# A change to a kernel

A Trainium2 kernel in raw Bass. Each change is traced through the code before it is run; then its result is given, and at the end why.

## The inputs

From the reference program:

~~~python
D_MODEL = 1024
BATCH = 1
SEQ = 256
DEPTH = 2
GRID_W = 64
CTX_LEN = 256
EPS = 1e-6
MLSTM_HEADS = 8
MLSTM_DQK = 64
MLSTM_DV = 64
MLSTM_CONV = 3
MLSTM_CHUNK = 64
DIFF_HEADS = 4
DIFF_DQK = 64
DIFF_DV = 128
ROPE_BASE = 10000.0
Q_BLOCK = 128
CONV_WIDTH = 31
D_FF = 2816
N_EXPERTS = 8
TOP_K = 2
D_FF_EXPERT = 2816
MOE_BLOCK = 128
MQK = MLSTM_HEADS * MLSTM_DQK
MV = MLSTM_HEADS * MLSTM_DV
MG = 4 * MLSTM_HEADS
DQK = DIFF_HEADS * 2 * DIFF_DQK
DVW = DIFF_HEADS * DIFF_DV
OFF_MQ = 0
OFF_MK = OFF_MQ + MQK
OFF_MV = OFF_MK + MQK
OFF_MO = OFF_MV + MV
OFF_MG = OFF_MO + MV
OFF_DQ = OFF_MG + MG
OFF_DK = OFF_DQ + DQK
OFF_DV = OFF_DK + DQK
IN0_WIDTH = OFF_DV + DVW
MIX0_WIDTH = MV + DVW
F32 = jnp.float32
CHUNK = 64
N_MIXERS = 2
MIX_WIDTH = D_MODEL // 2
SGU_CHUNK = 128
SGU_HEADS = 4
SGU_HEAD_DIM = MIX_WIDTH // SGU_HEADS
CONV_WIDTH_2 = 3
N_MEM = 256
XA_HEADS = 4
XA_HEAD_DIM = MIX_WIDTH // XA_HEADS
N_EXPERTS_2 = 16
N_GROUPS = 4
GROUP_SIZE = N_EXPERTS_2 // N_GROUPS
def setup_inputs(seed=0):
    out = dict(first_inputs(seed))
    for name, value in second_inputs(seed + 1).items():
        if name != "x":
            out[name + "_2"] = value
    return out
def setup_inputs(seed=0):
    import zlib
    import numpy as np
    out = dict(_drawn_inputs(seed))
    spreads = {}
    factors = {'sgu_ln_g_2': 5.386, 'sgu_ln_b_2': 15.381, 'sgu_b_2': 8.0}
    for name, (base, spread) in spreads.items():
        noise = np.random.default_rng([zlib.crc32(name.encode()), seed]).standard_normal(out[name].shape)
        drawn = base * np.exp(spread * noise) if base else spread * noise
        out[name] = jnp.asarray(drawn.astype(out[name].dtype))
    for name, factor in factors.items():
        out[name] = (out[name] * factor).astype(out[name].dtype)
    return out
~~~

## The kernel

This version passes the check below. Parts that the changes do not touch are left out, as marked.

~~~python
from contextlib import ExitStack
import numpy as np
import concourse.bass as bass
from concourse import mybir
P = 128
F32 = mybir.dt.float32
ALU = mybir.AluOpType
ACT = mybir.ActivationFunctionType
AX = mybir.AxisListType
D = 1024
KC = D // P
T = 256
TT = T // P
# ... lines 14 to 16 left out
FSTEP = 256
# ... lines 18 to 25 left out
XH = 4
TAPS = 31
# ... lines 28 to 31 left out
GR = 40
CAP = 96
LAG = 3
RING = 4
QUAD = 32
NBANK = 4
class Moe:
# ... lines 39 to 43 left out
        self.before = {}
# ... lines 45 to 52 left out
    def pieces(self, r):
        return [divmod(4 * r + g, 3) for g in range(4)]
    def home(self, i, c):
        return divmod(3 * i + c, 4)
# ... lines 57 to 69 left out
for _name in MOE1.counts():
    for _i, _m in enumerate(MOES):
        _m.before[_name] = sum(o.counts()[_name] for o in MOES[:_i])
def plan_stream():
# ... lines 74 to 77 left out
    g_at, pos, filled = {}, 0, [0] * RING
    def put(name):
        nonlocal pos
        s = pos % RING
        g_at[name] = (s, filled[s])
        filled[s] += 1
        pos += 1
    def blocks_follow():
        nonlocal pos
        pos += -pos % RING
# ... lines 88 to 94 stand in the diff
        put(n)
    blocks_follow()
# ... lines 97 to 108 stand in the diff
NFILL = len(FILL)
SLOTS = 2 * DH + MH
def fills_at(i):
    return FILL[NFILL * i // SLOTS:NFILL * (i + 1) // SLOTS] if 0 <= i < SLOTS else []
def lagged(chunks):
    out = []
    for i, f in enumerate(chunks):
        out += [f] + ([f"{chunks[i - 1]}T"] if i else [])
    return out + [f"{chunks[-1]}T"]
def plan_banks():
    names = [f"mod0_{c}" for c in range(4)] + [f"mod0_{c}T" for c in range(4)]
    names += ["dq0", "dq1", "dk0", "dk1", "dkc0", "dkc1", "dv0", "dv1", "dvc0", "dvc1", "ig", "fg"]
    names += ["mk0", "mk1", "mkc0", "mkc1", "mq0", "mq1"]
    names += ["mv0", "mv1", "mvc0", "mvc1", "mo0", "mo1", "dqT0", "dqT1", "dkT0", "dkT1", "gT"]
    for i in range(SLOTS + 2):
        names += fills_at(i) + [f"{f}T" for f in fills_at(i - 2)]
# ... lines 125 to 134 stand in the diff
    names += [f"zb{n}{j}" for n in range(4) for j in range(2)]
    names += [f"woB{n}{t}" for n in range(2) for t in range(TT)] + ["rtB", "posB"]
    return {n: (i % NBANK, i // NBANK) for i, n in enumerate(names)}
def two_blocks(nc, A, out):
    g_at = plan_stream()
    bank_of = plan_banks()
    with ExitStack() as ctx:
# ... lines 142 to 144 left out
        def sem(name):
            if name not in sems:
                sems[name] = ctx.enter_context(nc.semaphore(name))
            return sems[name]
# ... lines 149 to 152 left out
        XN = sb("XN", [P, TT, D])
        TOK = sb("TOK", [P, TT, D])
        wide = sb("wide", [P, 8 * D])
        T2 = sb("T2", [P, KC, T])
        RB = sb("RB", [P, 2, NCH])
        CB = sb("CB", [P, KC, P])
        ident = sb("ident", [P, P])
        def carve(region, at, *shape):
            n = int(np.prod(shape))
            v = region[:, at:at + n]
            if len(shape) == 1:
                return v
            names = "abcd"[:len(shape)]
            spec = " ".join(names)
            return v.rearrange(f"p ({spec}) -> p {spec}", **{names[i]: shape[i] for i in range(len(shape))})
        GP = carve(wide, 0, 2, D)
        T1 = carve(wide, 2 * D, KC, T)
        RS = carve(wide, 4 * D, 4, D)
        pack = T2[:, :, :].rearrange("p k t -> p (k t)")[:, 0:4 * P].rearrange("p (a n) -> p a n", a=4)
        PCOL = sb("PCOL", [P, 4, P])
# ... lines 173 to 178 left out
        sm = sb("sm", [P, 512])
        gbias = sb("gbias", [GR, 2])
# ... lines 181 to 193 left out
        H = sb("H", [P, 2, FSTEP])
# ... lines 195 to 203 left out
        WDs = (carve(arena, 3104, 2, 896), carve(T1[:, :, :].rearrange("p k t -> p (k t)"), 0, 2, 896))
# ... lines 205 to 211 left out
        T2f = T2[:, :, :].rearrange("p k t -> p (k t)")
        SEL = carve(T2f, 0, 2 * MH, P)
        XNf = XN[:, :, :].rearrange("p t n -> p (t n)")
# ... lines 215 to 220 left out
        gG = H[0:GR, :, :].rearrange("p a n -> p (a n)")
        nM = HT[0:GR, 0, :, :].rearrange("p a n -> p (a n)")
        gE = HT[0:GR, 1, :, :].rearrange("p a n -> p (a n)")
        WG = carve(RSf, 3104, KC, 2, GR)
        rope = carve(RSf, 2048, TT, 2, 64)
        lamv = carve(RSf, 2304, 4, DQ)
# ... lines 227 to 232 stand in the diff
        PMG = arena[:, 4096:4096 + 1536]
        HQ = carve(RB[:, :, :].rearrange("p a n -> p (a n)"), 0, 4, 2, P)
        YS = carve(T2f, 0, D)
        PMS = carve(T2f, D, 2, 2 * P)
        PTM = carve(T2f, D + 4 * P, 4, P)
# ... lines 238 to 242 left out
        first_parts = carve(T1[:, :, :].rearrange("p k t -> p (k t)"), 0, 4, NCH)
# ... lines 244 to 249 left out
        memT = T1
        kmT = carve(arena, 0, 2, XH, T)
        vm = carve(arena, 2048, 2, 2, NCH)
# ... lines 253 to 271 left out
        for i, n in enumerate(["mq", "mk", "mv", "mo"]):
            wsrc[n] = chunk(win, i * NCH)
        wsrc["gates"] = chunk(win, 2048, 32)
        for i, n in enumerate(["dq", "dk", "dv"]):
            wsrc[n] = chunk(win, 2080 + i * NCH)
        for c in range(2):
# ... lines 278 to 281 left out
            for l in range(2):
                wsrc[f"kv{l}_{c}"] = chunk(A["w_kv_2"][l], c * NCH)
# ... lines 284 to 291 left out
        for c in range(2):
            last_output.update({f"wo{c}": f"wo{c}1", f"pa{c}": f"pa{c}1", f"pg{c}": f"pg{c}1", f"pw2_{c}": f"pw2{c}1",
                                f"woA{c}": f"woA{c}1", f"woB{c}": f"woB{c}1", f"kv{c}_0": f"kv{c}k1", f"kv{c}_1": f"kv{c}v1"})
# ... lines 295 to 298 left out
        def wait_output(eng, name):
            b, n = bank_of[name]
# ... lines 301 to 327 left out
        def _(sp):
# ... lines 329 to 342 left out
            sp.dma_start(pack[0:TAPS * KC - P, 3, :], dw[P:TAPS * KC, :]).then_inc(sem("packed"), 16)
# ... lines 344 to 350 left out
            def load(name):
# ... lines 352 to 354 left out
                sp.dma_start(ring[:, s, :, 0:w], wsrc[name]).then_inc(sem(f"chunk_in{s}"), 16)
                holder[s] = name
            def dense_loads(w1, w3, w2):
                for st in range(NSTEP):
# ... lines 359 to 364 left out
                    for i, w in enumerate((w1, w3)):
# ... lines 366 to 372 left out
            def expert_loads(m, w1, w3, w2, updated):
                def columns(i):
                    b, q = divmod(i, m.steps)
                    e, st = divmod(q, m.halves)
                    return b * m.experts + e, slice(st * FSTEP, (st + 1) * FSTEP)
                def up(i):
# ... lines 379 to 384 left out
                    for h, w in enumerate((w1, w3)):
# ... lines 386 to 407 left out
            def second_loads(m, w1, w3, w2):
                with sp.If(spilled(sp, m) > 0):
                    with sp.Fori(0, m.bins) as b:
                        for r in range(2):
                            with sp.Fori(0, m.steps // unrolled(m)) as c:
                                for h in range(unrolled(m)):
                                    f = bass.ds(c * FSTEP, FSTEP) if m is MOE1 else slice(h * FSTEP, (h + 1) * FSTEP)
                                    sp.wait_ge(sem(f"baton{m.name}"), baton_at(m, b, r, c, h))
                                    for i, w in enumerate((w1, w3)):
# ... lines 417 to 422 left out
            load("mod0_0")
            sp.dma_start(X[:, :, :], A["x"][0].rearrange("(t p) d -> p t d", p=P)).then_inc(sem("x_loaded"), 16)
            load("mod0_1")
            sp.dma_start(TOK[:, :, :], A["ctx"][0].rearrange("(t p) d -> p t d", p=P)).then_inc(sem("ctx_loaded"), 16)
            for n in ["mod0_2", "mod0_3", "dq", "dk", "dv", "gates", "mk", "mq", "mv", "mo"] + FILL + GAP1 + ["wo0", "wo1"] + GAP2:
# ... lines 428 to 434 stand in the diff
            for n in ["za0", "za1", "za2", "woA0", "woA1"]:
                load(n)
            for l, m in ((0, MOEA), (1, MOEB)):
                expert_loads(m, lambda e: A["w_gate_2"][l, e], lambda e: A["w_up_2"][l, e], lambda e: A["w_down_2"][l, e], 5 + 2 * l)
                second_loads(m, lambda b, c: A["w_gate_2"][l, b * GS + c], lambda b, c: A["w_up_2"][l, b * GS + c],
# ... lines 440 to 447 left out
        def _(pool):
            cnt = {}
            def step(ins, name="pool_step"):
                cnt[name] = cnt.get(name, 0) + 1
                ins.then_inc(sem(name), 1)
                pool.wait_ge(sem(name), cnt[name])
            step(pool.memset(ident[:, :], 0.0))
            step(pool.affine_select(out=ident[:, :], in_=ident[:, :], compare_op=ALU.not_equal, fill=1.0, base=0,
# ... lines 456 to 460 left out
            step(pool.memset(gbias[:, :], 0.0))
            for d in range(2):
                for w in range(2):
                    pool.dma_start(gbias[32 * d:32 * d + 8, w:w + 1],
                                   A["l0_mlstm_gate_b"][16 * d + 8 * w:16 * d + 8 * w + 8].rearrange("(n a) -> n a", a=1)
                                   ).then_inc(sem("consts_in"), 16)
            for i, n in enumerate(("l0_lambda_q1", "l0_lambda_k1", "l0_lambda_q2", "l0_lambda_k2")):
# ... lines 468 to 508 left out
            pool.wait_ge(sem("x_updated"), 2)
            step(pool.memset(hT[:, :, 0:TAPS // 2], 0.0), "margins")
            step(pool.memset(hT[:, :, T + TAPS // 2:], 0.0), "margins")
            gate_rows(LATE + GAP5[:1])
            last = int(GAP5[1][5:])
# ... lines 514 to 533 stand in the diff
                                    pattern=[[1, P]], channel_multiplier=-1))
            iota = lambda dst, base, *pattern: pool.iota(dst, pattern=[list(q) for q in pattern], base=base, channel_multiplier=0,
                                                         allow_small_or_imprecise_dtypes=True)
            iota(slots2, CAP, (P, 2), (1, P))
            iota(chunks, 0, (0, 2), (1, CAP))
# ... lines 539 to 549 left out
        def _(pe):
            def bank_for(name):
                b, n = bank_of[name]
                if n:
                    pe.wait_ge(sem(f"bank_read{b}"), n)
                return banks[b]
            def filled(ins, name):
                ins.then_inc(sem(f"bank_ready{bank_of[name][0]}"), 1)
            seen = [0] * RING
            def chunk_in(name):
                s, _ = g_at[name]
                seen[s] += 1
                pe.wait_ge(sem(f"chunk_in{s}"), 16 * seen[s])
                return ring[:, s, :, :]
            turn = [0]
            def operand_chunk(k, fresh):
                if fresh and k % 2 == 0:
                    pe.wait_ge(sem("turned_read"), 4 * (turn[0] - 1) + k // 2 + 1)
            def tok_unit(name, src, t, w, n=NCH, lo=0, fresh=False):
                o = bank_for(name)
                for k in range(KC):
                    operand_chunk(k, fresh)
                    m = pe.matmul(o[:, lo:lo + n], src[:, k, t * P:(t + 1) * P], w[:, k, 0:n], start=k == 0, stop=k == KC - 1)
                filled(m, name)
                return m
            def feat_unit(name, src, j, w, fresh=False):
                o = bank_for(name)
                for i in range(2):
                    for k in range(KC):
                        operand_chunk(k, fresh and i == 0)
                        m = pe.matmul(o[:, i * T:(i + 1) * T], w[:, k, (2 * j + i) * P:(2 * j + i + 1) * P], src[:, k, :],
                                      start=k == 0, stop=k == KC - 1)
                filled(m, name)
                return m
            def mod_job(name):
                w = chunk_in(name)
                o = bank_for(name)
# ... lines 587 to 590 left out
                filled(m, name)
            def mod_turn(name):
                c = int(name[5:])
                i = MODS.index(name)
                o = bank_for(f"{name}T")
# ... lines 596 to 600 left out
                else:
                    for j in range(4):
                        m = pe.transpose(o[:, j * P:(j + 1) * P], src[:, j * P:(j + 1) * P], ident[:, :])
                filled(m, f"{name}T")
            def mod_jobs(chunks):
                for i, f in enumerate(chunks):
# ... lines 607 to 610 left out
            def first_mod_turn(c):
                o = bank_for(f"mod0_{c}T")
                for j in range(4):
                    m = pe.transpose(o[:, j * P:(j + 1) * P], first_parts[:, c, j * P:(j + 1) * P], ident[:, :])
                filled(m, f"mod0_{c}T")
            def turn_job(src, back=False):
                for b in range(4):
                    if turn[0]:
                        pe.wait_ge(sem("turned_read"), 4 * (turn[0] - 1) + b + 1)
                    for i in range(4):
# ... lines 621 to 628 stand in the diff
                            k, t = 2 * b + i // 2, i % 2
                            m = pe.transpose(banks[4 + b][:, i * P:(i + 1) * P], src[:, t, k * P:(k + 1) * P], ident[:, :])
                    m.then_inc(sem("turned"), 1)
                turn[0] += 1
            def wait_operand(n):
                pe.wait_ge(sem("operand_ready"), n)
            pe.wait_ge(sem("ident_made"), 1)
            pe.wait_ge(sem("packed"), 16 * 15)
            for i, n in enumerate((P, 80, P, TAPS * KC - P)):
                m = pe.transpose(banks[7][:, i * P:i * P + n], pack[0:n, i, :], ident[0:n, 0:n])
# ... lines 639 to 651 left out
            w = chunk_in("dq")
            for t in range(TT):
                tok_unit(f"dq{t}", T1, t, w)
            w = chunk_in("dk")
            for t in range(TT):
                tok_unit(f"dk{t}", T1, t, w)
            for j in range(2):
                feat_unit(f"dkc{j}", T2, j, w, fresh=j == 0)
            w = chunk_in("dv")
            for t in range(TT):
                tok_unit(f"dv{t}", T1, t, w)
            for t in range(TT):
                tok_unit(f"dvc{t}", T2, t, w)
            chunk_in("gates")
            pe.wait_ge(sem("gate_weights"), 1)
            for i, name in enumerate(("ig", "fg")):
                o = bank_for(name)
                for j, src in enumerate((T2, T1)):
                    for k in range(KC):
                        m = pe.matmul(o[0:GR, j * T:(j + 1) * T], WG[:, k, i, :], src[:, k, :], start=k == 0, stop=k == KC - 1)
                filled(m, name)
            w = chunk_in("mk")
            for j in range(2):
                feat_unit(f"mk{j}", T1, j, w)
            for j in range(2):
                feat_unit(f"mkc{j}", T2, j, w)
            w = chunk_in("mq")
            for j in range(2):
                feat_unit(f"mq{j}", T1, j, w)
            w = chunk_in("mv")
            for t in range(TT):
                tok_unit(f"mv{t}", T1, t, w)
            for t in range(TT):
                tok_unit(f"mvc{t}", T2, t, w)
            w = chunk_in("mo")
            for t in range(TT):
                m = tok_unit(f"mo{t}", T1, t, w)
            for i, n in enumerate("qk"):
                pe.wait_ge(sem("rotated"), i + 1)
                for b in range(2):
                    o = bank_for(f"d{n}T{b}")
                    for j in range(2):
                        for t in range(TT):
                            c = 2 * b + j
                            m = pe.transpose(o[:, j * T + t * P:j * T + (t + 1) * P],
                                             XN[:, t, i * NCH + c * P:i * NCH + (c + 1) * P], ident[:, :])
                    filled(m, f"d{n}T{b}")
            pe.wait_ge(sem("gate_rows"), 1)
            o = bank_for("gT")
            for s in range(4):
                pe.transpose(o[:, s * GR:(s + 1) * GR], gG[:, s * P:(s + 1) * P], ident[0:GR, 0:GR])
            for t in range(TT):
                m = pe.transpose(o[:, (4 + t) * GR:(5 + t) * GR], gE[:, t * P:(t + 1) * P], ident[0:GR, 0:GR])
            filled(m, "gT")
            pe.wait_ge(sem("diff_operands"), 1)
            def diff_scores(u):
                h, t = divmod(u, TT)
# ... lines 709 to 714 left out
            def diff_turn(u):
# ... lines 716 to 718 left out
                for s in range(4):
                    m = pe.transpose(banks[6][:, s * P:(s + 1) * P], PR[:, u % 2, s * P:(s + 1) * P], ident[:, :])
                m.then_inc(sem("diff_turned"), 1)
            def diff_values(u):
                h, t = divmod(u, TT)
# ... lines 724 to 826 left out
            def moe(m, src):
                xg = XGS[m.name]
                upto = lambda name, n: pe.wait_ge(sem(f"moe_{name}"), m.before[name] + n)
                half = 4 * CAP
# ... lines 831 to 900 left out
                def turn_places(b):
# ... lines 902 to 906 left out
                    for h in range(2):
                        for t in range(TT):
                            i = pe.transpose(banks[3][:, (2 * h + t) * P:(2 * h + t + 1) * P], PMS[:, t, h * P:(h + 1) * P], ident[:, :])
                    i.then_inc(sem("moe_places_turned"), 1)
                def scatter(b, p, o):
                    t, h = divmod(p, 2)
# ... lines 913 to 943 left out
                def fetch(b, r):
# ... lines 945 to 947 left out
                    for t in range(TT):
                        pe.transpose(banks[3][:, t * P:(t + 1) * P], PM2[:, t, :], ident[:, :])
# ... lines 950 to 960 left out
                def turn_again(b, r, c, h):
                    for j in range(2):
                        i = pe.transpose(banks[5][:, j * P:(j + 1) * P], H[:, 0, j * P:(j + 1) * P], ident[:, :])
# ... lines 964 to 970 left out
                def scatter_all(b, r):
                    for g in range(4):
                        t, w = divmod(g, 2)
# ... lines 974 to 976 left out
            def banks_read_before(name):
                i = list(bank_of).index(name)
                for b in range(NBANK):
                    pe.wait_ge(sem(f"bank_read{b}"), len([q for q in range(i) if q % NBANK == b]))
            banks_read_before(GAP3[0])
            dense_ffn()
            mod_jobs(GAP3)
            pe.wait_ge(sem("normed"), 4)
            turn_job(XN)
            for c in range(2):
                for w_ in ("pa", "pg"):
                    w = chunk_in(f"{w_}{c}")
                    for j in range(2):
                        feat_unit(f"{w_}{c}{j}", T1, j, w, fresh=w_ == "pa" and c == j == 0)
# ... lines 991 to 1013 stand in the diff
                o = bank_for(name)
                for t in range(TT):
                    for k in range(KC):
                        operand_chunk(k, t == 0)
                        m = pe.matmul(o[:, t * n:(t + 1) * n], T1[:, k, t * P:(t + 1) * P], wrt[:, k, lo:lo + n],
                                      start=k == 0, stop=k == KC - 1)
                filled(m, name)
            def places(m):
                name, nb = f"pos{m.name}", m.bins
                o = bank_for(name)
# ... lines 1024 to 1031 left out
                filled(i, name)
            router("rt1", 0, NE1)
# ... lines 1034 to 1038 left out
            for n in range(2):
                w = chunk_in(f"za{n}")
                for t in range(TT):
                    tok_unit(f"za{n}{t}", T1, t, w, fresh=n == t == 0)
            w = chunk_in("za2")
            for j in range(2):
                feat_unit(f"za2{j}", T1, j, w)
            pe.wait_ge(sem("sgu_in"), 16)
            o = bank_for("sguT")
            for h in range(XH):
                m = pe.transpose(o[:, h * P:(h + 1) * P], sguw[:, h, :], ident[:, :])
            filled(m, "sguT")
            def memory_attention(l, units):
                pe.wait_ge(sem("memory_operands"), l + 1)
                def scores(h):
# ... lines 1054 to 1056 left out
                    for t in range(TT):
                        m = pe.matmul(banks[4 + h % 2][:, t * T:(t + 1) * T], xqT[:, h, t * P:(t + 1) * P], kmT[:, l, h, :],
                                      start=True, stop=True)
                    m.then_inc(sem("mem_scored"), 1)
                def values(h):
# ... lines 1062 to 1065 left out
                    for c in range(2):
                        for t in range(TT):
                            m = pe.transpose(banks[6][:, c * T + t * P:c * T + (t + 1) * P], EM[:, h % 2, t, c * P:(c + 1) * P],
                                             ident[:, :])
# ... lines 1070 to 1073 left out
                    for c in range(2):
                        m = pe.matmul(banks[7][:, 0:T], vm[:, l, c, h * P:(h + 1) * P], PMT[:, h % 2, c, :],
# ... lines 1076 to 1084 left out
            for t in range(TT):
                o = bank_for(f"sg{t}")
                for h in range(XH):
                    m = pe.matmul(o[:, h * P:(h + 1) * P], sguT[:, h, :], UV[:, t, 1, h * P:(h + 1) * P], start=True, stop=True)
                filled(m, f"sg{t}")
            pe.wait_ge(sem("gated_tokens"), 1)
            for b in range(2):
                o = bank_for(f"tokT{b}")
                for j in range(2):
                    for t in range(TT):
                        c = 2 * b + j
                        m = pe.transpose(o[:, j * T + t * P:j * T + (t + 1) * P], TOK[:, t, c * P:(c + 1) * P], ident[:, :])
                filled(m, f"tokT{b}")
            pe.wait_ge(sem("cat_ready"), 1)
            for n in range(2):
                w = chunk_in(f"woA{n}")
                for t in range(TT):
                    tok_unit(f"woA{n}{t}", T2, t, w)
# ... lines 1103 to 1110 left out
            for n in range(4):
                w = chunk_in(f"zb{n}")
                for j in range(2):
                    feat_unit(f"zb{n}{j}", T1, j, w, fresh=n == j == 0)
# ... lines 1115 to 1124 left out
            for b in range(NBANK):
                pe.wait_ge(sem(f"bank_read{b}"), len([1 for v in bank_of.values() if v[0] == b]))
            moe(MOEB, X)
        @block.scalar
        def _(act):
            cnt = {}
            def step(ins, name="act_step"):
                cnt[name] = cnt.get(name, 0) + 1
                ins.then_inc(sem(name), 1)
                act.wait_ge(sem(name), cnt[name])
            def take(name):
                b, n = bank_of[name]
                act.wait_ge(sem(f"bank_ready{b}"), n + 1)
                return banks[b]
            def freed(ins, name):
                ins.then_inc(sem(f"bank_read{bank_of[name][0]}"), 1)
# ... lines 1141 to 1145 left out
            def operand(dst, scl=None, shf=None, ready=True):
                for b in range(4):
                    act.wait_ge(sem("turned"), 4 * turn[0] + b + 1)
                    for j in range(2):
                        k = 2 * b + j
                        src = banks[4 + b][:, j * T:(j + 1) * T]
                        if scl is None:
                            m = act.activation(dst[:, k, :], src, ACT.Copy)
                        else:
                            m = act.activation(dst[:, k, :], src, ACT.Identity, scale=scl[:, k:k + 1], bias=shf[:, k:k + 1])
                    m.then_inc(sem("turned_read"), 1)
                    cnt["turned_read"] = cnt.get("turned_read", 0) + 1
                turn[0] += 1
                act.wait_ge(sem("turned_read"), cnt["turned_read"])
                step(act.activation(sm[:, 500:501], sm[:, 500:501], ACT.Copy), "operand_ready")
# ... lines 1161 to 1172 left out
            def mod_parts(name):
                i = MODS.index(name)
                o = take(name)
                if i >= 2:
                    b, n = bank_of[f"{MODS[i - 2]}T"]
                    act.wait_ge(sem(f"bank_ready{b}"), n + 1)
                freed(act.activation(parts[i % 2], o[:, :], ACT.Copy), name)
                act.wait_ge(sem(f"bank_read{bank_of[name][0]}"), bank_of[name][1] + 1)
                act.activation(sm[:, 500:501], sm[:, 500:501], ACT.Copy).then_inc(sem("parts_taken"), 1)
            def copy_feat(name, dst):
                o = take(name)
                freed(act.activation(dst, o[:, :].rearrange("p (j t) -> p j t", j=2), ACT.Copy), name)
# ... lines 1185 to 1193 left out
            act.wait_ge(sem(f"bank_read{bank_of['ig'][0]}"), bank_of["ig"][1] + 1)
# ... lines 1195 to 1197 left out
            act.wait_ge(sem(f"bank_read{bank_of['fg'][0]}"), bank_of["fg"][1] + 1)
# ... lines 1199 to 1228 left out
            for u in range(2 * DH):
# ... lines 1230 to 1232 left out
                for i in range(2):
                    act.activation(EX[:, u % 2, i, :], banks[4 + i][:, :], ACT.Exp, scale=DQ ** -0.5,
                                   bias=sm[:, 48 + 2 * (u % 2) + i:49 + 2 * (u % 2) + i],
                                   accum_out=sm[:, 52 + 2 * (u % 2) + i:53 + 2 * (u % 2) + i]).then_inc(sem("diff_exp"), 1)
                if u >= 1:
# ... lines 1238 to 1240 left out
                    act.activation(PT[:, (u - 1) % 2, :], banks[6][:, :], ACT.Copy).then_inc(sem("diff_prob_turned"), 1)
# ... lines 1242 to 1244 left out
            act.activation(PT[:, 1, :], banks[6][:, :], ACT.Copy).then_inc(sem("diff_prob_turned"), 1)
# ... lines 1246 to 1251 left out
            for h in range(MH):
# ... lines 1253 to 1257 left out
                for d in range(2):
                    for s in range(2):
                        act.activation(WD[:, d, s * T:(s + 1) * T], banks[6][:, d * T:(d + 1) * T], ACT.Exp,
                                       bias=GCt[:, s, 32 * d + h:32 * d + h + 1])
# ... lines 1262 to 1269 left out
            def evict_tok(name, n, t):
                o = take(f"{name}{n}{t}")
                act.activation(XN[:, t, n * NCH:(n + 1) * NCH], o[:, :], ACT.Copy).then_inc(
                    sem(f"bank_read{bank_of[f'{name}{n}{t}'][0]}"), 1)
            root()
            root()
            operand(T1)
# ... lines 1277 to 1279 left out
            for f in GAP2:
                mod_parts(f)
            root()
            root()
            operand(T1, SCL[:, 2, :], MODX[:, 0, 24:32])
# ... lines 1285 to 1289 left out
            def take_turned(i, g, bank):
# ... lines 1291 to 1293 left out
                act.activation(HT[:, i % 2, :, :], bank[:, 0:2 * P].rearrange("p (j n) -> p j n", j=2),
                               ACT.Copy).then_inc(sem("hidden_turned"), 1)
# ... lines 1296 to 1301 left out
            for t in range(TT):
                for n in range(2):
                    act.activation(XN[:, t, n * NCH:(n + 1) * NCH], banks[4 + 2 * t + n][:, :], ACT.Copy).then_inc(
                        sem("sums_taken"), 1)
            act.wait_ge(sem("sums_taken"), 2 * TT)
            act.activation(sm[:, 500:501], sm[:, 500:501], ACT.Copy).then_inc(sem("ys_ready"), 1)
            for f in GAP3:
                mod_parts(f)
            def moe(m, scl=None, shf=None):
                xg = XGS[m.name]
                upto = lambda name, n: act.wait_ge(sem(f"moe_{name}"), m.before[name] + n)
                half = 4 * CAP
                def rows(dst, bank, half):
                    if scl is None:
                        return act.activation(dst[:, 4 * half:4 * half + 4, :], bank[:, :].rearrange("p (k n) -> p k n", k=4), ACT.Copy)
                    for k in range(4):
                        c = 4 * half + k
                        i = act.activation(dst[:, c, :], bank[:, k * P:(k + 1) * P], ACT.Identity,
                                           scale=scl[:, c:c + 1], bias=shf[:, c:c + 1])
                    return i
                def gathered(n):
                    at, k = divmod(n, KC)
                    upto("gathered", n + 1)
                    o = banks[3] if at else banks[4 + n % 4]
                    dst = xg[:, k, at * half:(at + 1) * half]
                    if scl is None:
                        i = act.activation(dst, o[:, 0:half], ACT.Copy)
                    else:
                        i = act.activation(dst, o[:, 0:half], ACT.Identity, scale=scl[:, k:k + 1], bias=shf[:, k:k + 1])
# ... lines 1331 to 1336 left out
                def take_round(r):
# ... lines 1338 to 1340 left out
                    act.activation(HQ[:, r % 4, :, :], banks[2][:, 2 * P * (r % 2):2 * P * (r % 2 + 1)].rearrange("p (j n) -> p j n", j=2),
                                   ACT.Copy).then_inc(sem("moe_hidden_turned"), 1)
                def take_bin(b):
# ... lines 1344 to 1346 left out
                    act.activation(PTM[:, :, :], banks[3][:, :].rearrange("p (a n) -> p a n", a=4), ACT.Copy).then_inc(
                        sem("moe_places_taken"), 1)
                    upto("down_done", (b + 1) * m.steps)
                    for h in range(2):
                        i = act.activation(YS[:, h * NCH:(h + 1) * NCH], banks[4 + 2 * (b % 2) + h][:, :], ACT.Copy)
# ... lines 1352 to 1364 left out
                def take(b, r):
                    act.activation(sgates[:, 0, 0:m.experts], banks[3][:, 2 * P:2 * P + m.experts], ACT.Copy)
                    act.activation(PTM2[:, :, :], banks[3][:, 0:2 * P].rearrange("p (t n) -> p t n", t=TT), ACT.Copy)
                    rows(XG2, banks[0], 0)
                    return rows(XG2, banks[1], 1)
                def silu(b, r, c, h):
                    return act.activation(SG[:, 0, :], banks[4][:, 0:FSTEP], ACT.Silu)
                def take_hidden(b, r, c, h):
                    return act.activation(HT[:, 0, :, :], banks[5][:, 0:2 * P].rearrange("p (j n) -> p j n", j=2), ACT.Copy)
                second_pass(act, m, [(3, take)], [(1, silu), (4, take_hidden)], [])
            root()
# ... lines 1376 to 1381 stand in the diff
                    o = take(f"pg{c}{j}")
                    if i >= 2:
                        act.wait_ge(sem("glu"), i - 1)
                    for q in range(2):
                        k = 4 * c + 2 * j + q
                        m = act.activation(SGC[:, i % 2, q * T:(q + 1) * T], o[:, q * T:(q + 1) * T], ACT.Sigmoid,
# ... lines 1388 to 1401 stand in the diff
                    sem("turned_read"), 1)
                cnt["turned_read"] += 1
            turn[0] += 1
            for f in GAP4:
                mod_parts(f)
            root()
            act.wait_ge(sem("conv_normed"), 1)
            for t in range(TT):
# ... lines 1410 to 1420 stand in the diff
                m = act.activation(gates[:, t, 0:NE1], gates[:, t, 0:NE1], ACT.Exp, bias=sm[:, 60 + t:61 + t])
            step(m, "router_act")
            moe(MOE1, SCL[:, 4, :], MODX[:, 1, 24:32])
            root()
            operand(T1)
            for n in range(2):
                for t in range(TT):
                    o = take(f"za{n}{t}")
                    freed(act.activation(UV[:, t, n, :], o[:, :], ACT.Gelu), f"za{n}{t}")
            step(act.activation(sm[:, 500:501], sm[:, 500:501], ACT.Copy), "gelu_done")
            for j in range(2):
                copy_feat(f"za2{j}", xqT[:, 2 * j:2 * j + 2, :])
            step(act.activation(sm[:, 500:501], sm[:, 500:501], ACT.Copy), "memory_operands")
            o = take("sguT")
            freed(act.activation(sguT, o[:, :].rearrange("p (h i) -> p h i", h=XH), ACT.Copy), "sguT")
            def memory_attention(units):
                for h in range(XH + 1):
                    u = units + h
                    if h < XH:
# ... lines 1440 to 1442 left out
                        for t in range(TT):
                            c = 2 * (u % 2) + t
                            act.activation(EM[:, h % 2, t, :], banks[4 + h % 2][:, t * T:(t + 1) * T], ACT.Exp, scale=P ** -0.5,
                                           bias=sm[:, 48 + c:49 + c], accum_out=sm[:, 52 + c:53 + c]).then_inc(sem("mem_exp"), 1)
                    if h:
# ... lines 1448 to 1450 left out
                        act.activation(PMT[:, (h - 1) % 2, :, :], banks[6][:, :].rearrange("p (c t) -> p c t", c=2),
                                       ACT.Copy).then_inc(sem("mem_prob_turned"), 1)
                        act.wait_ge(sem("mem_summed"), u)
                        step(act.activation(T2[:, 4 + h - 1, :], banks[7][:, 0:T], ACT.Copy), "mem_out")
# ... lines 1455 to 1457 left out
            for b in range(2):
                copy_feat(f"tokT{b}", T2[:, 2 * b:2 * b + 2, :])
            step(act.activation(sm[:, 500:501], sm[:, 500:501], ACT.Copy), "cat_ready")
            root()
            operand(T1)
            for l, name in ((0, "A"), (1, "B")):
                o = take(f"rt{name}")
                m = act.activation(gates[:, :, 0:NE2], o[:, 0:TT * NE2].rearrange("p (t e) -> p t e", t=TT), ACT.Sigmoid)
                freed(m, f"rt{name}")
                moe(MOEA if l == 0 else MOEB)
                root()
                if l == 0:
                    operand(T1)
                    for j in range(2):
                        copy_feat(f"zb0{j}", bgT[:, 2 * j:2 * j + 2, :])
                    for j in range(2):
                        copy_feat(f"zb1{j}", cgT[:, 2 * j:2 * j + 2, :])
                    step(act.activation(sm[:, 500:501], sm[:, 500:501], ACT.Copy), "conv_gates")
                    for j in range(2):
                        copy_feat(f"zb3{j}", xqT[:, 2 * j:2 * j + 2, :])
                    step(act.activation(sm[:, 500:501], sm[:, 500:501], ACT.Copy), "memory_operands")
                    memory_attention(XH)
                    root()
                    operand(T1)
        @block.vector
        def _(dve):
            cnt = {}
            def step(ins, name="dve_step"):
                cnt[name] = cnt.get(name, 0) + 1
                ins.then_inc(sem(name), 1)
                dve.wait_ge(sem(name), cnt[name])
            def take(name):
                b, n = bank_of[name]
                dve.wait_ge(sem(f"bank_ready{b}"), n + 1)
                return banks[b]
            def free(ins, name):
                b, n = bank_of[name]
                ins.then_inc(sem(f"bank_read{b}"), 1)
                dve.wait_ge(sem(f"bank_read{b}"), n + 1)
# ... lines 1497 to 1622 left out
            dve.wait_ge(sem(f"chunk_in{s}"), 16 * (g_at["gates"][1] + 1))
# ... lines 1624 to 1715 left out
            dve.wait_ge(sem(f"bank_read{bank_of['mo1'][0]}"), bank_of["mo1"][1] + 1)
# ... lines 1717 to 1749 left out
            for a in range(4):
                d, t = divmod(a, TT)
# ... lines 1752 to 1790 left out
            for n in range(2):
                for t in range(TT):
                    b, k = bank_of[f"wo{n}{t}"]
                    dve.wait_ge(sem(f"bank_read{b}"), k + 1)
# ... lines 1795 to 1801 left out
            for i in range(U_FFN):
# ... lines 1803 to 1805 left out
                dve.tensor_tensor(H[:, i % 2, :], SG[:, i % 2, :], banks[i % 2][:, FSTEP:NCH], ALU.mult).then_inc(sem("hidden"), 1)
# ... lines 1807 to 1814 left out
            for f in GAP3:
# ... lines 1816 to 1818 left out
            for c in range(2):
                for j in range(2):
                    b, k = bank_of[f"pg{c}{j}"]
                    dve.wait_ge(sem(f"bank_read{b}"), k + 1)
                    o = take(f"pa{c}{j}")
                    i = 2 * c + j
                    for q in range(2):
                        k = 4 * c + 2 * j + q
                        m = dve.scalar_tensor_tensor(hT[:, k, TAPS // 2:TAPS // 2 + T], o[:, q * T:(q + 1) * T], PCOL[:, 1, 48 + k:49 + k],
                                                     SGC[:, i % 2, q * T:(q + 1) * T], ALU.add, ALU.mult)
                    free(m, f"pa{c}{j}")
                    step(dve.memset(junk, 0.0), "glu")
# ... lines 1831 to 1837 stand in the diff
                        r = tap * KC + k
                        taken += 1
                        w = PCOL[:, 2 + r // P, r % P:r % P + 1]
                        if q == 0 and (half, tap) in late_at:
                            mod_job(LATE[late_at.index((half, tap))])
                        if tap == 0:
                            dve.tensor_scalar(T2[:, k, :], hT[:, k, 0:T], w, PCOL[:, 1, 40 + k:41 + k], ALU.mult, ALU.add
                                              ).then_inc(sem("tap"), 1)
                        else:
                            dve.wait_ge(sem("tap"), taken - width)
                            dve.scalar_tensor_tensor(T2[:, k, :], hT[:, k, tap:tap + T], w, T2[:, k, :], ALU.mult, ALU.add
                                                     ).then_inc(sem("tap"), 1)
                dve.wait_ge(sem("tap"), taken)
# ... lines 1851 to 1854 left out
            for f in GAP4:
                mod_job(f)
            step(gains(4, 1, 1, MODX[:, 1, 32:40]))
            for n in range(2):
                for t in range(TT):
                    o = take(f"pw2{n}{t}")
                    free(dve.tensor_tensor(XN[:, t, n * NCH:(n + 1) * NCH], o[:, :], RS[:, 3, n * NCH:(n + 1) * NCH], ALU.add), f"pw2{n}{t}")
# ... lines 1862 to 1880 left out
            for f in GAP5:
                mod_job(f)
            o = take("rt1")
            free(dve.tensor_copy(gates[:, :, 0:NE1], o[:, 0:TT * NE1].rearrange("p (t e) -> p t e", t=TT)), "rt1")
# ... lines 1885 to 1896 left out
            def sort_tokens(m, mask):
                nb = m.bins
                step(dve.tensor_copy(chosen[:, :, 0:nb], mask), "bins_chosen")
                o = take(f"pos{m.name}")
# ... lines 1901 to 1907 left out
            def moe(m):
                upto = lambda name, n: dve.wait_ge(sem(f"moe_{name}"), m.before[name] + n)
                half = 4 * CAP
                wide_chunks = chunks[:, 0, :] if m is MOE1 else chunks[:, :, :].rearrange("p a n -> p (a n)")
                n = 2 * half // m.bins
                for t in range(TT):
                    i = dve.tensor_tensor(PMG[:, t * 2 * half:(t + 1) * 2 * half].rearrange("p (b n) -> p b n", b=m.bins),
# ... lines 1915 to 1927 left out
                def multiply(r):
# ... lines 1929 to 1931 left out
                    if m is MOE1:
                        i = dve.tensor_tensor(H[:, r % 2, :], SG[:, r % 2, :], banks[r % 2][:, FSTEP:NCH], ALU.mult)
                    else:
                        b, q = divmod(r, 3 * m.steps // 4)
                        x, q = divmod(q, 3)
# ... lines 1937 to 1997 left out
            def memory_attention(units):
                def bias(h):
# ... lines 2000 to 2017 left out
            dve.wait_ge(sem(f"bank_read{b}"), k + 1)
# ... lines 2019 to 2039 left out
            def group_router(name):
                b, k = bank_of[f"rt{name}"]
                dve.wait_ge(sem(f"bank_read{b}"), k + 1)
# ... lines 2043 to 2089 left out
def rope_table():
    width, axis = 64, 32
# ... lines 2092 to 2117 left out
~~~

## The check

Each version is built for the chip and then run in the instruction-level simulator with its race detector on. The run must end, and the outputs must be finite and agree with the reference within bounds. A version can fail by a data race, a semaphore race, a deadlock, NaN or inf, wrong values, a read of memory that it has not written, or a refusal by the build. The simulator fills memory that was never written with NaN and refuses most reads of bytes that still belong to an earlier tile.

## Change 1, to the kernel above

~~~diff
--- before.py
+++ after.py
@@ -88,7 +88,7 @@
     for n in names:
         put(n)
     blocks_follow()
-    for n in GAP3 + ["pa0", "pg0", "pa1", "pg1"] + LATE + MEMORY + GAP4 + ["pw2_0", "pw2_1"] + GAP5:
+    for n in GAP3 + ["pa0", "pg0", "pa1", "pg1"] + LATE + MEMORY + GAP4 + ["kv1_1", "pw2_0", "pw2_1"] + GAP5:
         put(n)
     blocks_follow()
     for n in ["za0", "za1", "za2", "woA0", "woA1"]:
@@ -97,12 +97,14 @@
     for n in ["zb0", "zb1", "zb2", "zb3", "woB0", "woB1"]:
         put(n)
     return g_at
+NDIAG = 16
+TAP_CHUNKS = (3, 7)
 FILL = ["mod0_6", "mod0_7", "mod0_8", "mod0_9", "mod1_3"]
 GAP1 = ["mod0_4", "mod0_5", "mod0_10"]
 GAP2 = ["mod0_11", "mod1_0"]
 GAP3 = ["mod1_1", "mod1_2"]
 LATE = ["mod1_4", "mod1_5", "mod1_6", "mod1_7"]
-MEMORY = ["kv0_0", "kv0_1", "kv1_0", "kv1_1"]
+MEMORY = ["kv0_0", "kv0_1", "kv1_0"]
 GAP4 = ["mod1_8", "mod1_9"]
 GAP5 = ["mod1_10", "mod1_11"]
 MODS = FILL + GAP1 + GAP2 + GAP3 + LATE + GAP4 + GAP5
@@ -125,10 +127,10 @@
     names += lagged(GAP1)
     names += [f"wo{n}{t}" for n in range(2) for t in range(TT)] + lagged(GAP2) + lagged(GAP3)
     names += [f"{w}{c}{j}" for c in range(2) for w in ("pa", "pg") for j in range(2)]
-    names += lagged(LATE)
-    names += [f"kv{l}{w}{j}" for l in range(2) for w in "kv" for j in range(2)]
-    names += lagged(GAP4) + [f"pw2{n}{t}" for n in range(2) for t in range(TT)]
-    names += lagged(GAP5) + ["rt1", "pos1"]
+    names += lagged(LATE) + ["taps0", "taps1"]
+    names += ["kv0k0", "kv0k1", "kv0v0", "kv0v1", "kv1k0", "kv1k1"]
+    names += lagged(GAP4) + ["kv1v0"] + [f"pw2{n}{t}" for n in range(2) for t in range(TT)]
+    names += lagged(GAP5) + ["kv1v1", "rt1", "pos1"]
     names += [f"za{n}{j}" for n in range(3) for j in range(2)] + ["sguT"]
     names += [f"sg{t}" for t in range(TT)] + ["tokT0", "tokT1"]
     names += [f"woA{n}{t}" for n in range(2) for t in range(TT)] + ["rtA", "posA"]
@@ -227,6 +229,7 @@
         rk = carve(arena, 4096, 2, P)
         RB2 = carve(arena, 4352, 2, NCH)
         hT = carve(dreg, 0, KC, T + TAPS - 1)
+        diags = carve(XNf, 0, NDIAG, P)
         SGC = carve(dreg, 2304, 2, NCH)
         XGS = {"1": carve(wide, 2 * D, KC, NE1 * CAP), "A": carve(wide, D, KC, NG * CAP), "B": carve(wide, D, KC, NG * CAP)}
         XG2 = carve(wide, 2 * D, KC, P)
@@ -428,7 +431,7 @@
                 load(n)
             sp.wait_ge(sem("x_updated"), 1)
             dense_loads(A["l0_ffn_w1"], A["l0_ffn_w3"], A["l0_ffn_w2"])
-            for n in GAP3 + ["pa0", "pg0", "pa1", "pg1"] + LATE + MEMORY + GAP4 + ["pw2_0", "pw2_1"] + GAP5:
+            for n in GAP3 + ["pa0", "pg0", "pa1", "pg1"] + LATE + MEMORY + GAP4 + ["kv1_1", "pw2_0", "pw2_1"] + GAP5:
                 load(n)
             expert_loads(MOE1, lambda e: A["l1_moe_w1"][e], lambda e: A["l1_moe_w3"][e], lambda e: A["l1_moe_w2"][e], 3)
             second_loads(MOE1, lambda b, c: A["l1_moe_w1"][b], lambda b, c: A["l1_moe_w3"][b], lambda b, c: A["l1_moe_w2"][b])
@@ -514,20 +517,6 @@
             pool.dma_start(RB2[:, 0, :], row(A["l1_mod_b"][last * NCH:(last + 1) * NCH], NCH)).then_inc(sem("last_rows_in"), 16)
             pool.dma_start(RB2[:, 1, :], row(A["l1_ffn_post_g"][last % 2 * NCH:(last % 2 + 1) * NCH], NCH)).then_inc(
                 sem("last_rows_in"), 16)
-            k = KC - 1
-            acc = T2[:, k, :]
-            pool.wait_ge(sem("glu"), 4)
-            pool.wait_ge(sem("operand_ready"), 5)
-            for tap in range(TAPS):
-                r = tap * KC + k
-                w = PCOL[:, 2 + r // P, r % P:r % P + 1]
-                if tap == 0:
-                    step(pool.tensor_scalar(acc, hT[:, k, 0:T], w, PCOL[:, 1, 40 + k:41 + k], ALU.mult, ALU.add))
-                else:
-                    term = H[:, tap % 2, :]
-                    step(pool.tensor_scalar(term, hT[:, k, tap:tap + T], w, None, ALU.mult))
-                    step(pool.tensor_tensor(acc, acc, term, ALU.add))
-            step(pool.memset(gbias[:, :], 0.0), "chunk_convolved")
             wait_output(pool, GAP5[-1] + "T")
             step(pool.memset(CBf[:, 0:2 * P], 1.0))
             step(pool.affine_select(out=upper, in_=upper, compare_op=ALU.is_ge, fill=0.0, base=-1,
@@ -621,8 +610,7 @@
                         if back:
                             if b % 2 == 0 and i == 0:
                                 pe.wait_ge(sem("convolved"), b // 2 + 1)
-                                if b:
-                                    pe.wait_ge(sem("chunk_convolved"), 1)
+                                pe.wait_ge(sem("chunk_convolved"), b // 2 + 1)
                             t, k = b % 2, 4 * (b // 2) + i
                             m = pe.transpose(banks[4 + b][:, i * P:(i + 1) * P], src[:, k, t * P:(t + 1) * P], ident[:, :])
                         else:
@@ -991,23 +979,40 @@
             pe.wait_ge(sem("mem_loaded"), 16)
             turn_job(TOK)
             mod_jobs(LATE)
+            def tap_products(u):
+                k = TAP_CHUNKS[u]
+                o = bank_for(f"taps{u}")
+                pe.wait_ge(sem("glu"), k // 2 + 1)
+                for tap in range(TAPS):
+                    n = TAPS * u + tap
+                    pe.wait_ge(sem("diag_made"), n + 1)
+                    m = pe.matmul(o[:, 0:T], diags[:, n % NDIAG, :], hT[:, k, tap:tap + T], start=tap == 0, stop=tap == TAPS - 1)
+                    if tap < TAPS - 1:
+                        m.then_inc(sem("diag_used"), 1)
+                filled(m, f"taps{u}")
+            for u in range(2):
+                tap_products(u)
             wait_operand(6)
             for l in range(2):
                 w = chunk_in(f"kv{l}_0")
                 for j in range(2):
                     feat_unit(f"kv{l}k{j}", memT, j, w)
-                w = chunk_in(f"kv{l}_1")
-                for j in range(2):
-                    tok_unit(f"kv{l}v{j}", memT, j, w)
+                if l == 0:
+                    w = chunk_in("kv0_1")
+                    for j in range(2):
+                        tok_unit(f"kv0v{j}", memT, j, w)
             turn_job(T2, back=True)
             mod_jobs(GAP4)
+            w_kv = chunk_in("kv1_1")
+            tok_unit("kv1v0", memT, 0, w_kv)
             pe.wait_ge(sem("normed"), 5)
             turn_job(XN)
             for n in range(2):
                 w = chunk_in(f"pw2_{n}")
                 for t in range(TT):
-                    tok_unit(f"pw2{n}{t}", T1, t, w, fresh=n == t == 0)
+                    tok_unit(f"pw2{n}{t}", T2, t, w, fresh=n == t == 0)
             mod_jobs(GAP5)
+            tok_unit("kv1v1", memT, 1, w_kv)
             pe.wait_ge(sem("normed"), 6)
             turn_job(XN)
             def router(name, lo, n):
@@ -1376,6 +1381,16 @@
             root()
             act.wait_ge(sem("conv_gains"), 1)
             operand(T1, SCL[:, 3, :], MODX[:, 1, 0:8])
+            def make_diag(n):
+                u, tap = divmod(n, TAPS)
+                r = tap * KC + TAP_CHUNKS[u]
+                if n >= NDIAG:
+                    old = n - NDIAG
+                    act.wait_ge(sem("diag_used"), old + 1 if old < TAPS else old)
+                act.activation(diags[:, n % NDIAG, :], ident[:, :], ACT.Identity, scale=PCOL[:, 2 + r // P, r % P:r % P + 1]
+                               ).then_inc(sem("diag_made"), 1)
+            for n in range(NDIAG):
+                make_diag(n)
             for c in range(2):
                 for j in range(2):
                     i = 2 * c + j
@@ -1388,14 +1403,27 @@
                                            bias=PCOL[:, 1, 56 + k:57 + k])
                     freed(m, f"pg{c}{j}")
             operand(memT)
-            for f in LATE:
-                mod_parts(f)
-            for l in range(2):
-                for j in range(2):
-                    copy_feat(f"kv{l}k{j}", kmT[:, l, 2 * j:2 * j + 2, :])
-                for j in range(2):
-                    o = take(f"kv{l}v{j}")
-                    freed(act.activation(vm[:, l, j, :], o[:, :], ACT.Copy), f"kv{l}v{j}")
+            late = list(LATE)
+            for n in range(NDIAG, 2 * TAPS):
+                if late and n % 4 == 0:
+                    mod_parts(late.pop(0))
+                make_diag(n)
+            for u in range(2):
+                k = TAP_CHUNKS[u]
+                o = take(f"taps{u}")
+                m = act.activation(T2[:, k, :], o[:, 0:T], ACT.Identity, bias=PCOL[:, 1, 40 + k:41 + k])
+                freed(m, f"taps{u}")
+                act.wait_ge(sem(f"bank_read{bank_of[f'taps{u}'][0]}"), bank_of[f"taps{u}"][1] + 1)
+                act.activation(sm[:, 500:501], sm[:, 500:501], ACT.Copy).then_inc(sem("chunk_convolved"), 1)
+            def copy_values(l, j):
+                o = take(f"kv{l}v{j}")
+                freed(act.activation(vm[:, l, j, :], o[:, :], ACT.Copy), f"kv{l}v{j}")
+            for j in range(2):
+                copy_feat(f"kv0k{j}", kmT[:, 0, 2 * j:2 * j + 2, :])
+            for j in range(2):
+                copy_values(0, j)
+            for j in range(2):
+                copy_feat(f"kv1k{j}", kmT[:, 1, 2 * j:2 * j + 2, :])
             for b in range(4):
                 act.wait_ge(sem("turned"), 4 * turn[0] + b + 1)
                 act.activation(XN[:, b % 2, (b // 2) * NCH:(b // 2 + 1) * NCH], banks[4 + b][:, :], ACT.Copy).then_inc(
@@ -1410,11 +1438,13 @@
                 m = act.activation(XN[:, t, :], XN[:, t, :], ACT.Silu)
             act.wait_ge(sem("normed"), 4)
             m.then_inc(sem("normed"), 1)
-            operand(T1)
+            copy_values(1, 0)
+            operand(T2)
             for f in GAP5:
                 mod_parts(f)
             root()
             root()
+            copy_values(1, 1)
             operand(T1, SCL[:, 4, :], MODX[:, 1, 24:32])
             act.wait_ge(sem("router_max"), 1)
             for t in range(TT):
@@ -1831,7 +1861,8 @@
             dve.wait_ge(sem("operand_ready"), 5)
             late_at = [(0, 5), (0, 7), (0, 9), (0, 11)]
             taken = 0
-            for half, width in enumerate((4, 3)):
+            width = 3
+            for half in range(2):
                 for tap in range(TAPS):
                     for q in range(width):
                         k = 4 * half + q
~~~

### Trace

1. Hunks in the diff's order.
 - `plan_stream`: `kv1_1` moves from after `kv1_0` to after `GAP4`, changing its ring slot.
 - Constants: `NDIAG = 16`, `TAP_CHUNKS = (3, 7)`; `MEMORY` loses `kv1_1`.
 - `plan_banks`: `taps0`, `taps1` follow `lagged(LATE)`; `kv1v0` and `kv1v1` move later.
 - Buffers: `diags` is carved from `XNf`, 16 × 128 columns.
 - `sp`: the load list follows the new stream order.
 - `pool`: the chunk-7 convolution and its `chunk_convolved` increment go.
 - `pe`, `turn_job`: `chunk_convolved` is awaited at 1 and at 2.
 - `pe`: `tap_products` is added, with `diag_made` and `diag_used`; the kv1 values are split; pw2 reads `T2`.
 - `act`: `make_diag` is added before the GLU, then interleaved with `mod_parts(LATE)`; then come the taps evictions and moved value copies, and `operand(T2)`.
 - `dve`: both halves use `width = 3`.

2. Stream order. `plan_stream` and the `sp` loop both use `GAP3 + [...] + LATE + MEMORY + GAP4 + ["kv1_1", "pw2_0", "pw2_1"] + GAP5`. PE calls `chunk_in` for kv0_0, kv0_1, kv1_0, then runs GAP4, then kv1_1, then pw2. The orders agree. `w_kv` is still used for `kv1v1` after GAP5: does a later load overwrite its slot? After kv1_1 come pw2_0, pw2_1, mod1_10 in the other three slots, and mod1_11 in the same slot, four places later. The reuse wait is in the left-out lines of `load`, which consult `last_output`. The `last_output` entry for kv1_1 is `kv1v1`, which PE issues only after `mod_jobs(GAP5)`, and that job needs mod1_11. If the load of mod1_11 does wait on that output, it forms a second cycle. The wait itself is not printed, so this remains a suspicion.

3. Diagonals. 16 × 128 = 2048 fp32 columns, exactly `XN`'s 2 × 1024. `operand(T1, SCL[:, 3, :], ...)` waits for all four `turned` increments, so the PE transposes of XN have completed before ACT writes `diags`. Each write is an SBUF-to-SBUF activation with a [P,1] scale from `PCOL`, a legal form. The index r = tap·8 + k reaches 30·8 + 7 = 247, giving PCOL row 3, column 119, which is inside the buffer. The product sum over p of diag[p, m]·hT[p, t] scales each partition by its own weight, and 256 output columns fit one bank.

4. Counts of `diag_used`. Taps 0 to 29 of u = 0 give 30 increments, and tap 30 gives none because its increment goes to `bank_ready`. For n = 16, old = 0 and the wait is for 1. For n = 46, old = 30 and the wait is for 31. Increment 31 belongs to n = 31, a later matmul, and the Trainium skill states that matmuls complete in program order, so the slot has been read. n = 31 uses slot 15, whose diagonal was made before n = 46, so that wait is not circular. For n = 61, old = 45 and the wait is for 45: 30 from u = 0, then n = 31..45 give 15 more. The total is 45, so the arithmetic holds.

5. Who reaches the first `diag_used`? PE order is `turn_job(TOK)`, `mod_jobs(LATE)`, then `tap_products(0)`. The first increment comes from the matmul n = 0, after everything in `mod_jobs(LATE)` has been issued. ACT order after `operand(memT)` is:
 `if late and n % 4 == 0: mod_parts(late.pop(0))`, then `make_diag(n)`.
 - n = 16: `mod_parts("mod1_4")`, then `make_diag(16)` waits `diag_used >= 1`.
 - n = 20: `mod_parts("mod1_5")`, reached only after `make_diag(19)` has seen `diag_used >= 4`.
 - n = 24 and 28: mod1_6 and mod1_7, after 8 and 12.
 So ACT takes one LATE chunk and then needs PE to have entered `tap_products`.

6. Can PE get through `mod_jobs(LATE)` with only mod1_4 taken? `lagged(LATE)` gives, from some index i: mod1_4 (i), mod1_5 (i+1), mod1_4T (i+2), mod1_6 (i+3), mod1_5T (i+4), mod1_7 (i+5), mod1_6T (i+6), mod1_7T (i+7), then taps0 (i+8). With `NBANK = 4`, mod1_7 shares a bank with mod1_5. `bank_for("mod1_7")` executes `pe.wait_ge(sem(f"bank_read{b}"), n)`, where n counts every earlier output of that bank, mod1_5 included. The read of mod1_5 is counted by `freed(act.activation(parts[i % 2], o[:, :], ACT.Copy), name)` inside `mod_parts("mod1_5")`, which ACT issues at n = 20. Each output is freed once, so no surplus increment can stand in.

7. The body of `mod_jobs` is partly left out, so could it skip mod1_7 and reach the taps? taps0 (i+8) shares a bank with mod1_4 and mod1_5T. `bank_for("taps0")` therefore needs mod1_5T filled and read. Filling that name is the work of `mod_turn("mod1_5")`, whose source is the copied parts that `mod_parts("mod1_5")` produces. Both routes need ACT to be past n = 19 before PE's first tap matmul.

8. The cycle closes. ACT waits at `make_diag(16)` for `diag_used >= 1`; PE waits, at the latest in `bank_for("mod1_7")`, for the read of mod1_5; that read stands behind ACT's wait. DVE cannot break it: its `mod_job(LATE[...])` at taps 5, 7, 9 and 11 consumes turned outputs and gives no `diag_used`. The sixteen diagonals made in advance do not help, because PE has not begun to consume them.

9. Remaining places, briefly. DVE with width 3 covers k = 0,1,2 and 4,5,6; ACT writes 3 and 7, so all eight chunks have an owner. `taken - width` waits for the same chunk's previous tap. `turn_job(T2, back=True)` asks for `chunk_convolved` 1 and 2, and ACT gives two. The removed Pool block's waits on `glu` and `operand_ready` go with its accesses; `tap_products` waits `glu` at 2 and 4 for its own chunks. `operand(T2)` before pw2 overwrites the convolution result after the back turn, and PE then reads `T2` under `fresh`. Nothing here comes before step 8.

10. Forecast: the certain fault is the wait cycle between ACT's diagonal recycling and PE's LATE modulation jobs, met on every schedule because both queues are in order. The kv1_1 slot question of step 2 would come later and is only possible. No race or bad value in the printed lines precedes the stall, so the run should stop with ACT, PE and DVE blocked.

Verdict before the run: it deadlocks (chance of passing: 3 in 100).

### Result

The version deadlocked.

~~~text
DeadlockException: Deadlock detected!
simulate(): machine quiescent with 9 timeline(s) still parked — deadlock:
  Core 0: PE waits for ACT, ACT waits for PE.
  The program has branches, so an instruction said to be still to come may never run.
  Core 0: PE is stuck at I-3077 (EventSemaphore, just before kernel.py:589): parts_taken (Sem176) is 13 and must be >= 14. ACT I-12391 (Activation, kernel.py:1186) would add 1, but comes 6 instructions after I-12380, where ACT is stuck; 6 more instructions would add to it.
  Core 0: ACT is stuck at I-12380 (Activation, kernel.py:1390): diag_used (Sem189) is 0 and must be >= 1. PE I-3104 (Matmult, kernel.py:989) would add 1, but comes 22 instructions after I-3077, where PE is stuck; 59 more instructions would add to it.
  Core 0: SP is stuck at I-192 (DMACopy, kernel.py:358): bank_ready2 (Sem109) is 19 and must be >= 20. PE I-3088 (Matmult, kernel.py:578) would add 1, but comes 10 instructions after I-3077, where PE is stuck; 14 more instructions would add to it.
  Core 0: PL is stuck at I-1371 (DMACopy, kernel.py:501): rows_used (Sem147) is 5 and must be >= 6. DVE I-14773 (TensorTensor, kernel.py:1615) would add 1, but comes 2 instructions after I-14770, where DVE is stuck; 2 more instructions would add to it.
  Core 0: DVE is stuck at I-14770 (EventSemaphore, ju
~~~

## Trying a fix

Steps 5 to 8 found it: ACT holds `diag_used` 0 of 1; PE stops slightly earlier, at `parts_taken` 13 of 14, `mod1_5`. A repair must take all of LATE before recycling diagonals. Step 2's `kv1_1` cycle likely follows, so `kv1v1` must precede GAP5.

~~~diff
--- before.py
+++ after.py
@@ -131,5 +131,5 @@
     names += ["kv0k0", "kv0k1", "kv0v0", "kv0v1", "kv1k0", "kv1k1"]
     names += lagged(GAP4) + ["kv1v0"] + [f"pw2{n}{t}" for n in range(2) for t in range(TT)]
-    names += lagged(GAP5) + ["kv1v1", "rt1", "pos1"]
+    names += ["kv1v1"] + lagged(GAP5) + ["rt1", "pos1"]
     names += [f"za{n}{j}" for n in range(3) for j in range(2)] + ["sguT"]
     names += [f"sg{t}" for t in range(TT)] + ["tokT0", "tokT1"]
@@ -1012,6 +1012,6 @@
                 for t in range(TT):
                     tok_unit(f"pw2{n}{t}", T2, t, w, fresh=n == t == 0)
+            tok_unit("kv1v1", memT, 1, w_kv)
             mod_jobs(GAP5)
-            tok_unit("kv1v1", memT, 1, w_kv)
             pe.wait_ge(sem("normed"), 6)
             turn_job(XN)
@@ -1404,8 +1404,7 @@
                     freed(m, f"pg{c}{j}")
             operand(memT)
-            late = list(LATE)
+            for f in LATE:
+                mod_parts(f)
             for n in range(NDIAG, 2 * TAPS):
-                if late and n % 4 == 0:
-                    mod_parts(late.pop(0))
                 make_diag(n)
             for u in range(2):
@@ -1441,9 +1440,9 @@
             copy_values(1, 0)
             operand(T2)
+            copy_values(1, 1)
             for f in GAP5:
                 mod_parts(f)
             root()
             root()
-            copy_values(1, 1)
             operand(T1, SCL[:, 4, :], MODX[:, 1, 24:32])
             act.wait_ge(sem("router_max"), 1)
~~~

ACT now takes all LATE parts without needing `diag_used`, so PE reaches the taps. `kv1v1` then finishes before `mod1_11` is needed in its ring slot. It shares a bank with `pw200`, which DVE frees, and `mod1_11T`, which follows ACT's copy; later bank counts stay unchanged. Left-out waits around `hT` margins and reused `XN` could still hide a race, but the printed order favours a pass. Chance of passing: 77 in 100.

The patched version passed the check.

The run confirms that the patched version completes; it was not run on a chip. The patch cures the wait cycle, giving up ACT's LATE interleaving and `kv1v1` as work after GAP5. The `kv1v1` hunks rest on `load`'s left-out wait, which the SP line of the first result shows for another chunk; no run tested these hunks alone. "must take all of LATE" and "`kv1v1` must precede GAP5" are too strong: PE could interleave taps, and of GAP5 only mod1_11 takes `kv1_1`'s slot.

## Why change 1 failed

The rule comes from the code and the message: with both queues in order, ACT may not wait for `diag_used` before it has taken what PE needs to reach `tap_products`. The earlier kernel took all LATE chunks in one loop and had no `diag_used`. A chip would hang too: the debugging page of the Trainium skill names unsatisfiable semaphore waits as a cause.

The trace in hindsight. The trace's forecast was right. Steps 5 to 8 decided it, and their recounted thresholds (1, 4, 8, 12, and bank indices i to i+8) hold. The message places PE's stop at `parts_taken`, before the "at the latest" point in `bank_for("mod1_7")`; the wait itself is in left-out lines, and steps 6 and 7 found the same cycle by printed bank waits.

Step 2's suspicion of a second cycle rested on the left-out lines of `load`. Stream index 39 puts `kv1_1` in slot 3, as index 43 does mod1_11. The SP line of the first result supports it: SP stops at the `dma_start` of `load` for `bank_ready2` at 20, which is the output of mod1_7, the chunk that held the slot of mod1_8. The run stopped before the load of mod1_11, so the second cycle itself was not seen, and the patched version removes it by issuing `kv1v1` before GAP5. The first result also left `diag_used` recycling untested; the patched version ran it.

To carry over. When a producer's loop with a recycling wait is interleaved with work that its consumer needs before consuming anything, list both queues in order and check that everything the consumer needs comes before the first recycling wait. When a load moves in a ring, check that the last use of its slot precedes the first use of the next load there.
